# A change to a kernel

A Trainium2 kernel in Tile. Each change is traced through the code before it is run; then its result is given, and at the end why.

## The inputs

From the reference program:

~~~python
D_MODEL = 1024
BATCH = 1
SEQ = 512
DEPTH = 1
D_MIX = 2 * D_MODEL
D_ML = D_MIX // 2
N_ML_HEADS = 4
ML_HEAD_DIM = D_ML // N_ML_HEADS
QK_CONV = 4
ML_CHUNK = 128
D_CV = D_MIX - D_ML
CV_KERNEL = 31
N_IN = 2 * D_ML + D_ML + D_ML + 2 * N_ML_HEADS + 2 * D_CV
D_FF = ((8 * D_MODEL // 3 + 127) // 128) * 128
FFN_KERNEL = 3
N_MOD = 6
EPS = 1e-6
kernel_name = "hymba_style_mlstm_conformer_convffn_block"
_drawn_inputs = setup_inputs
def setup_inputs(seed: int = 0) -> dict:
    key = jax.random.key(seed)
    ks = jax.random.split(key, 24)
    def nrm(k, shape, scale):
        return jax.random.normal(k, shape, jnp.float32) * scale
    def gain(k, shape):
        return 1.0 + nrm(k, shape, 0.05)
    Ly = DEPTH
    fbias = jnp.linspace(3.0, 6.0, N_ML_HEADS, dtype=jnp.float32)[None, :] + nrm(ks[9], (Ly, N_ML_HEADS), 0.1)
    return {
        "x": nrm(ks[0], (BATCH, SEQ, D_MODEL), 1.0),
        "c": nrm(ks[1], (BATCH, D_MODEL), 1.0),
        "ada_w": nrm(ks[2], (Ly, D_MODEL, N_MOD * D_MODEL), 0.5 * D_MODEL ** -0.5),
        "ada_b": nrm(ks[3], (Ly, N_MOD * D_MODEL), 0.02),
        "mix_pre_g": gain(ks[4], (Ly, D_MODEL)),
        "mix_post_g": gain(ks[5], (Ly, D_MODEL)),
        "w_in": nrm(ks[6], (Ly, D_MODEL, N_IN), D_MODEL ** -0.5),
        "qk_conv_w": nrm(ks[7], (Ly, QK_CONV, 2 * D_ML), QK_CONV ** -0.5),
        "qk_conv_b": nrm(ks[8], (Ly, 2 * D_ML), 0.02),
        "igate_b": nrm(ks[10], (Ly, N_ML_HEADS), 0.1),
        "fgate_b": fbias,
        "ml_norm_g": gain(ks[11], (Ly, D_ML)),
        "cv_dw_w": nrm(ks[12], (Ly, CV_KERNEL, D_CV), CV_KERNEL ** -0.5),
        "cv_dw_b": nrm(ks[13], (Ly, D_CV), 0.02),
        "cv_ln_g": gain(ks[14], (Ly, D_CV)),
        "cv_ln_b": nrm(ks[15], (Ly, D_CV), 0.02),
        "w_out": nrm(ks[16], (Ly, D_MIX, D_MODEL), D_MIX ** -0.5),
        "ffn_pre_g": gain(ks[17], (Ly, D_MODEL)),
        "ffn_post_g": gain(ks[18], (Ly, D_MODEL)),
        "ffn_up": nrm(ks[19], (Ly, D_MODEL, 2 * D_FF), D_MODEL ** -0.5),
        "ffn_conv_w": nrm(ks[20], (Ly, FFN_KERNEL, 2 * D_FF), FFN_KERNEL ** -0.5),
        "ffn_conv_b": nrm(ks[21], (Ly, 2 * D_FF), 0.02),
        "ffn_down": nrm(ks[22], (Ly, D_FF, D_MODEL), D_FF ** -0.5),
    }
def setup_inputs(seed=0):
    import zlib
    import numpy as np
    out = dict(_drawn_inputs(seed))
    spreads = {}
    factors = {'mix_pre_g': 3.764,
     'mix_post_g': 3.507,
     'qk_conv_b': 64.0,
     'igate_b': 200.0,
     'ml_norm_g': 5.96,
     'cv_dw_b': 6.54,
     'cv_ln_g': 4.35,
     'cv_ln_b': 22.314,
     'ffn_pre_g': 3.004,
     'ffn_post_g': 3.99,
     'ffn_conv_b': 7.391}
    for name, (base, spread) in spreads.items():
        noise = np.random.default_rng([zlib.crc32(name.encode()), seed]).standard_normal(out[name].shape)
        drawn = base * np.exp(spread * noise) if base else spread * noise
        out[name] = __import__('jax').numpy.asarray(drawn.astype(out[name].dtype))
    for name, factor in factors.items():
        out[name] = (out[name] * factor).astype(out[name].dtype)
    return out
~~~

## The kernel

This version passes the check below. Parts that the changes do not touch are left out, as marked.

~~~python
from contextlib import ExitStack, contextmanager
import numpy as np
import concourse.bass as bass
import concourse.tile as tile
from concourse import mybir
from concourse._compat import with_exitstack
from concourse.masks import make_identity
F32 = mybir.dt.float32
F32R = mybir.dt.float32r
BF16 = mybir.dt.bfloat16
AF = mybir.ActivationFunctionType
ALU = mybir.AluOpType
PSUM = bass.MemoryType.PSUM
P = 128
D = 1024
T = 512
KT = D // P
NT = T // P
H = 4
DH = 256
DFF = 2816
NF = DFF // P
# ... lines 23 to 30 left out
RAWS = 2
VEC = {}
# ... lines 33 to 43 left out
def decoder_layer(ctx, tc, w_glu0, x, xT, c, adaT, vecs, w_glu, w_qko, w_v0, w_v, w_out, w_up, w_down, out):
    nc = tc.nc
    V, S, G, PE = nc.vector, nc.scalar, nc.gpsimd, nc.tensor
    const = ctx.enter_context(tc.tile_pool(name="const", bufs=1))
    slots = ctx.enter_context(tc.tile_pool(name="slots", bufs=SLOTS))
    wpool = ctx.enter_context(tc.tile_pool(name="wpool", bufs=WSLOTS))
    raws = ctx.enter_context(tc.tile_pool(name="raws", bufs=RAWS))
    upool = ctx.enter_context(tc.tile_pool(name="upool", bufs=1))
    dram = ctx.enter_context(tc.tile_pool(name="dram", bufs=1, space=bass.MemoryType.DRAM))
    adas = ctx.enter_context(tc.tile_pool(name="adas", bufs=ADAS))
    vpool = ctx.enter_context(tc.tile_pool(name="vpool", bufs=2))
    cvs = ctx.enter_context(tc.tile_pool(name="cvs", bufs=CVS))
    small = ctx.enter_context(tc.tile_pool(name="small", bufs=6))
    psum = ctx.enter_context(tc.tile_pool(name="psum", bufs=1, space=PSUM))
    @contextmanager
    def in_order():
# ... lines 60 to 64 left out
        for ins in traced[a:]:
            if ins.engine in (V.engine, S.engine, G.engine):
# ... lines 67 to 70 left out
    def slot(name, dt=F32):
        return slots.tile([P, T], dt, tag="t", name=name)
    def mmbank(name):
        return psum.tile([P, T], F32, tag="mm", bufs=4, name=name)
    def atbank(name):
        return psum.tile([P, T], F32, tag="at", bufs=2, name=name)
# ... lines 77 to 79 left out
    def cvbank(name):
        return cvpool[0].tile([P, T], F32, tag="cv", name=name)
    ident = const.tile([P, P], F32, name="ident")
    make_identity(nc, ident)
    ones = const.tile([P, P], F32, name="ones")
    V.memset(ones, 1.0)
    tri = const.tile([P, P], F32, name="tri")
    G.affine_select(out=tri, in_=ones, pattern=[[1, P]], compare_op=ALU.is_ge, fill=0.0, base=0, channel_multiplier=-1)
    cmask = const.tile([P, P], F32, name="cmask")
    V.memset(cmask, 0.0)
    G.affine_select(out=cmask, in_=cmask, pattern=[[1, P]], compare_op=ALU.is_ge, fill=1e30, base=0, channel_multiplier=-1)
    zero = const.tile([P, 1], F32, name="zero")
    V.memset(zero, 0.0)
    mhalf = const.tile([P, NT], F32, name="mhalf")
    V.memset(mhalf, -0.5)
    vec = const.tile([P, NVEC], F32, name="vec")
    cb = const.tile([P, D], F32, name="cb")
# ... lines 97 to 99 left out
    xn = [[slot(f"xn{tt}_{hf}") for hf in range(2)] for tt in range(NT)]
# ... lines 101 to 112 left out
    first_silu = const.tile([P, 1], F32, name="first_silu")
    S.activation(first_silu, zero, AF.Silu)
    mod = const.tile([P, 48], F32, name="mod")
# ... lines 116 to 128 left out
    def w_split(src, name, pool=None, tag="w", eng=None):
# ... lines 130 to 134 left out
        (eng or G).tensor_tensor(out=lo[:, :n], in0=src, in1=hi[:, :n].bitcast(F32), op=ALU.subtract)
        return hi, lo
    def w_load(view, name, pool=None, tag="w"):
        n = view.shape[1]
        r = raws.tile([P, 2048], F32, tag="raw", name=name)
# ... lines 140 to 145 left out
    def mm3(ps, a, b, start, stop):
        PE.matmul(ps, a[0], b[0], start=start, stop=False)
        PE.matmul(ps, a[0], b[1], start=False, stop=False)
        PE.matmul(ps, a[1], b[0], start=False, stop=stop)
    def colsum(acc, n, name):
        ps = atbank(name)
# ... lines 152 to 154 left out
    def bcast(col, n, name, bank=atbank):
        ps = bank(name)
# ... lines 157 to 159 left out
    def rms_bcast(ps, n, scale, name, bank=atbank):
# ... lines 161 to 164 left out
        G.tensor_tensor(out=r[:, :m], in0=t[:, :m], in1=mhalf[:, :m], op=ALU.pow)
# ... lines 166 to 170 left out
    def first_load(k):
        r = raws.tile([P, 2048], F32, tag="raw", name=f"ada{k}")
        for i in range(2):
            nc.sync.dma_start(r[:, i * D : (i + 1) * D], adaT[k][:, i * D : (i + 1) * D])
        first.append(r)
# ... lines 176 to 179 left out
    xjunks = [slot(f"xjunk{hf}") for hf in range(2)]
    TURNED = KT // 2
    def x_turn(tt, xs):
        dg = slot(f"dg{tt}")[:, :P]
# ... lines 184 to 187 left out
    xT_ps = [mmbank(f"xT{j}") for j in range(TURNED)]
    rb_ps = atbank("rb")
    last = None
    for tt in range(NT):
        if tt == 2:
            bp1 = const.tile([P, KT], F32, name="bp1")
            V.tensor_scalar(out=bp1, in0=vcols("ada_b", 0, 2 * KT).rearrange("p (j two) -> p j two", two=2)[:, :, 0], scalar1=1.0, scalar2=None,
                            op0=ALU.add)
            g32 = const.tile([P, KT], F32, name="g32")
# ... lines 197 to 200 left out
        if tt == 1:
            S.activation(cb, cps, AF.Silu)
            cspool.__exit__(None, None, None)
            cvpool.append(ctx.enter_context(tc.tile_pool(name="cvpool", bufs=2, space=PSUM)))
# ... lines 205 to 208 left out
        G.tensor_tensor(out=last[:, 1:], in0=last[:, :1], in1=mhalf[:, :1], op=ALU.pow)
    x_turn(NT - 1, last)
    rb = slot("rb_s")
    part = {}
    def ada_sum(k, i):
        if i == 0:
            part[k] = small.tile([P, 2], F32, tag="adap", name=f"adap{k}")
        junk = small.tile([P, D], BF16, tag="junk", bufs=1, name=f"junk{k}_{i}")
        V.scalar_tensor_tensor(out=junk, in0=first[k][:, i * D : (i + 1) * D], scalar=1.0, in1=cb, op0=ALU.mult, op1=ALU.mult,
                               accum_out=part[k][:, i : i + 1])
    for i in range(2):
        ada_sum(0, i)
    xr = [slot(f"xr{j}") for j in range(KT)]
# ... lines 222 to 226 left out
    def u_tiles(name):
        hi = upool.tile([P, KT, T], F32R, tag="uh", name=f"{name}h")
        lo = upool.tile([P, KT, T], F32R, tag="ul", name=f"{name}l")
        return hi, lo, [(hi[:, j, :], lo[:, j, :]) for j in range(KT)]
    _, _, u = u_tiles("u")
# ... lines 232 to 241 left out
    banks0 = [mmbank(f"glu{i}") if i < 4 else atbank(f"glu{i}") if i < 6 else cvbank(f"glu{i}") for i in range(G0)]
    def passes(wk, k, which):
        for a, b in ((0, 0), (1, 0), (0, 1)):
            for i in which:
                PE.matmul(banks0[i], blk(wk, i)[a], u[k][b], start=k == 0 and a == b, stop=False)
    for k in range(KT):
# ... lines 248 to 262 left out
        V.tensor_scalar(out=gs, in0=part[k][:, :1], scalar1=bp1[:, k : k + 1], scalar2=g32[:, k : k + 1], op0=ALU.add, op1=ALU.mult)
        V.tensor_scalar(out=sh, in0=part[k][:, 1:], scalar1=vcol("ada_b", 2 * k + 1), scalar2=None, op0=ALU.add)
# ... lines 265 to 300 left out
        else:
            for i, ps in enumerate(banks0):
                mm3(ps, blk(wk, i), u[k], False, k == KT - 1)
    opening.__exit__(None, None, None)
    for i, ps in enumerate(banks0):
# ... lines 306 to 310 left out
    def glu_gate(i):
        t = slot(f"gt{i}")
# ... lines 313 to 315 left out
    def proj(ps, pieces, off):
        for k in range(KT):
            mm3(ps, blk(pieces, off + k), u[k], k == 0, k == KT - 1)
    for i in range(G0 // 2):
        glu_gate(i)
    for i in range(G0 // 2, KT):
        glu_weights(i)
        for half in range(2):
            ps = mmbank(f"glu{i}_{half}")
# ... lines 325 to 327 left out
    cvw = const.tile([P, CK * KT], F32, name="cvw")
# ... lines 329 to 331 left out
    gz = const.tile([P, NT, 2 * H], F32, name="gz")
    GB = 2 * H
    def make_v(h):
        n = DH + (0 if h else GB)
        wv = []
        for q in range(0, KT, 4):
            r = raws.tile([P, 2048], F32, tag="raw", name=f"wv{h}_{q}")
# ... lines 339 to 343 left out
            else:
                wv += [tuple(w[:, :n] for w in w_split(r[:, i * n : (i + 1) * n], f"wv{h}_{q + i}")) for i in range(4)]
        dt = F32R if h in SPLIT else F32
        va = vpool.tile([P, 2 * T + 8], dt, tag="vh", name=f"v{h}").rearrange("p (c n) -> p c n", c=NT)
        V.tensor_copy(va[:, :, DH:], ones[:, None, :2].to_broadcast([P, NT, 2]))
        vs[h] = [va[:, cc, :] for cc in range(NT)]
        if h in SPLIT:
            vl = [slot(f"vl{h}_{i}", F32R) for i in range(2)]
            vl = [vl[cc // 2][:, (cc % 2) * DH : (cc % 2 + 1) * DH] for cc in range(NT)]
            vs[h] = [(va[:, cc, :], vl[cc]) for cc in range(NT)]
        banks = [mmbank(f"v{h}_{tt}") for tt in range(NT)]
        for tt, ps in enumerate(banks):
            ts = slice(tt * P, (tt + 1) * P)
            for k in range(KT):
                mm3(ps[:, :n], (u[k][0][:, ts], u[k][1][:, ts]), wv[k], k == 0, k == KT - 1)
            if h == 0:
                V.tensor_tensor(out=gz[:, tt, :], in0=ps[:, DH : DH + GB], in1=vcols("gate_b", 0, GB), op=ALU.add)
            S.activation(va[:, tt, :DH], ps[:, :DH], AF.Copy)
            if h in SPLIT:
                V.tensor_tensor(out=vl[tt], in0=ps[:, :DH], in1=va[:, tt, :DH].bitcast(F32), op=ALU.subtract)
            if tt > 1:
                yield
    def pair(z, hi, lo):
# ... lines 367 to 369 left out
    def conv4(ps, i, name):
        t = slot(f"{name}c")
        w = lambda tap: vcol("qk_conv_w", tap * 16 + i)
        S.activation(t, ps, AF.Identity, bias=vcol("qk_conv_b", i), scale=w(3))
# ... lines 374 to 377 left out
    ghalf = const.tile([P, KT], F32, name="ghalf")
# ... lines 379 to 383 left out
    def head_load(h):
        pieces = []
        for part in range(3):
            pieces += w_load(w_qko[3 * h + part], f"wqko{h}_{part}")
        heads[h] = (pieces, [], [], [])
    def head_proj(h, i):
        pieces, qs, ks, so = heads[h]
        ps = mmbank(f"qko{h}_{i}")
        proj(ps, pieces, i * KT)
        e = 2 * h + i % 2
        if i < 2:
            qs.append(conv4(ps, e, f"q{h}_{i}"))
        elif i < 4:
            ks.append(conv4(ps, 8 + e, f"k{h}_{i}"))
        else:
            t = slot(f"so{h}_{i}")
            S.activation(t, ps, AF.Tanh, scale=0.5)
            so.append(t)
# ... lines 402 to 404 left out
    def attention(h):
        _, qs, ks, so = heads[h]
# ... lines 407 to 409 left out
        for cc in range(NT):
            n = NS[cc]
            sp = atbank(f"s{h}_{cc}")
            for d in range(2):
                if two:
                    mm3(sp[:, :n], [z[:, cc * P : (cc + 1) * P] for z in ks[d]], [z[:, cc * P :] for z in qs[d]], d == 0, d == 1)
# ... lines 416 to 418 left out
            if two:
                E[h][cc] = pair(E[h][cc], *halves_e[cc])
# ... lines 421 to 424 left out
        hn = [slot(f"hn{h}_{i}") for i in range(2)]
        for tt in range(NT):
            o = atbank(f"o{h}_{tt}")
# ... lines 428 to 445 left out
        G.tensor_tensor(out=dm, in0=dm, in1=dm, op=ALU.mult)
        G.tensor_tensor(out=ssq, in0=ssq, in1=dm, op=ALU.add)
        G.tensor_tensor(out=fac, in0=ssq, in1=mhalf, op=ALU.pow)
# ... lines 449 to 452 left out
        for e in range(2):
            tp = atbank(f"hT{h}_{e}")
# ... lines 455 to 459 left out
            hi, lo = slot(f"hh{h}_{e}", F32R), slot(f"hl{h}_{e}", F32R)
# ... lines 461 to 464 left out
    for _ in make_v(0):
        pass
    def g16(name):
        return const.tile([P, NT, H], F32, name=name)
    fpre = gz[:, :, H : 2 * H]
    fa, fe, fu, fl, fr, lf = (g16(f"g_{i}") for i in ("fa", "fe", "fu", "fl", "fr", "lf"))
    S.activation(fa, fpre, AF.Abs)
    S.activation(fe, fa, AF.Exp, scale=-1.0)
    V.tensor_scalar(out=fu, in0=fe, scalar1=1.0, scalar2=None, op0=ALU.add)
    S.activation(fl, fu, AF.Ln)
    V.reciprocal(fr, fu)
    V.scalar_tensor_tensor(out=fa, in0=fu, scalar=-1.0, in1=fe, op0=ALU.add, op1=ALU.subtract)
    V.tensor_tensor(out=fr, in0=fr, in1=fa, op=ALU.mult)
    V.tensor_tensor(out=fl, in0=fl, in1=fr, op=ALU.subtract)
    V.scalar_tensor_tensor(out=lf, in0=fpre, scalar=0.0, in1=fl, op0=ALU.min, op1=ALU.subtract)
# ... lines 480 to 487 left out
    Ms = const.tile([P, T], F32R, name="Ms")
    V.memset(Ms.bitcast(F32), 0.0)
    rowsel = const.tile([P, H], F32R, name="rowsel")
    V.tensor_tensor(out=rowsel, in0=ident[:, :H], in1=ident[:, LOW : LOW + H], op=ALU.add)
    def make_E(h):
        mb = atbank(f"Mb{h}")
        PE.matmul(mb, rowsel[:, h : h + 1].to_broadcast([P, P]), Ms, start=True, stop=True)
        md = slot(f"Md{h}")
# ... lines 496 to 507 left out
    fps = atbank("fcum")
# ... lines 509 to 515 left out
    aps = atbank("aT")
    for tt in range(NT):
        PE.matmul(aps[:H, tt * P : (tt + 1) * P], ga[:, tt, :], ident, start=True, stop=True)
    Mr = slot("Mr")[:H, :]
# ... lines 520 to 523 left out
    mps = atbank("mtok")
# ... lines 525 to 534 left out
    gains = const.tile([P, 4 * KT], F32, name="gains")
    rows_d = [dram.tile([D], F32, tag=f"row{i}", name=f"row_d{i}") for i in range(4)]
    def send_rows(a, n, queue=nc.scalar):
        ps = mmbank(f"gT{a}") if a == KT else atbank(f"gT{a}")
        PE.transpose(ps[:n, :P], gains[:, a : a + n], ident)
        t = slot(f"gTs{a}")[:, :P]
# ... lines 541 to 543 left out
    def row(i, make, name, queue=nc.scalar):
        rows = make(name) if make is not cvtile else [make(f"{name}r{hf}") for hf in range(2)]
        for hf, r in enumerate(rows):
# ... lines 547 to 557 left out
    def token_factor(sq, name):
# ... lines 559 to 561 left out
        G.tensor_tensor(out=r, in0=t, in1=mhalf[:, :1], op=ALU.pow)
# ... lines 563 to 567 left out
    msq = const.tile([P, 2 * NT], F32, name="msq")
    def wo_rows(hf, g):
        return w_load(w_out[hf, g], f"wo{hf}_{g}")
    mixa = [mmbank(f"mixa{tt}") for tt in range(NT)]
    def mix_first(n):
# ... lines 573 to 575 left out
        for tt, ps in enumerate(mixa):
            mm3(ps, (hy[k][0][:, tok(tt)], hy[k][1][:, tok(tt)]), wo[0][n % 4], n == 0, n == 2 * KT - 1)
    ys = [None] * KT
    ysum = const.tile([P, T], F32, name="ysum")
    ysq = const.tile([P, T], F32, name="ysq")
    last_tap = [None]
    def cv_block(j, behind=None):
        tc.cur_priority += LATER
        cp = cvbank(f"cv{j}")
# ... lines 585 to 587 left out
        for d in range(1, SIDE + 1):
# ... lines 589 to 592 left out
            if side is not None:
                G.tensor_tensor(out=side[:, d:], in0=side[:, d:], in1=t[:, d:], op=ALU.add)
# ... lines 595 to 604 left out
        if side is not None:
            G.tensor_tensor(out=y, in0=y, in1=side, op=ALU.add)
        ys[j] = y
        if j:
# ... lines 609 to 613 left out
            if j > 1:
                G.tensor_tensor(out=ysq, in0=ysq, in1=dl, op=ALU.add)
            G.tensor_tensor(out=ysum, in0=mean_of, in1=y, op=ALU.add)
# ... lines 617 to 619 left out
    def norm_mean():
        tot = cvbank("ytot")
# ... lines 622 to 629 left out
    def norm_sums():
        yr.append(colsum(ysq, T, "ry_s"))
    def norm_rows():
        yb = rms_bcast(yr[0], T, 1.0 / D, "ry", cvbank)
        for j in range(KT):
            V.tensor_tensor(out=ys[j], in0=ys[j], in1=yb, op=ALU.mult)
            S.activation(ys[j], ys[j], AF.Silu, bias=vcol("cv_ln_b", j), scale=vcol("cv_ln_g", j))
            hi, lo = slot(f"yh{j}", F32R), slot(f"yl{j}", F32R)
# ... lines 638 to 640 left out
    for h in range(H - 1):
# ... lines 642 to 656 left out
        if h + 1 in SPLIT:
            for zs in heads[h + 1][1:3]:
                zs[:] = [pair(z, slot(f"qkh{h}", F32R), slot(f"qkl{h}", F32R)) for z in zs]
# ... lines 660 to 665 left out
        for _ in steps:
# ... lines 667 to 693 left out
    for _ in steps:
        pass
    spare.append(upool.tile([P, KT, T], F32, tag="ul", name="spare"))
# ... lines 697 to 703 left out
    mg = [slot(f"mg{tt}") for tt in range(NT)]
    x1 = [[slot(f"x1_{tt}_{hf}") for hf in range(2)] for tt in range(NT)]
# ... lines 706 to 710 left out
    for tt, ps in enumerate(mixa):
        V.tensor_tensor(out=mg[tt], in0=ps, in1=g1r[0], op=ALU.mult)
        sq_sum(ps, msq[:, 2 * tt : 2 * tt + 1], f"mixa{tt}")
    banks = [atbank(f"mixb{tt}") if tt < 2 else cvbank(f"mixb{tt}") for tt in range(NT)]
    for n_, k in enumerate(MIX[:KA]):
        if n_ % 4 == 0:
            wo = wo_rows(1, n_ // 4)
        for tt, ps in enumerate(banks):
            mm3(ps, (hy[k][0][:, tok(tt)], hy[k][1][:, tok(tt)]), wo[n_ % 4], n_ == 0, False)
# ... lines 720 to 723 left out
    HT = T // 2
    u2h = upool.tile([P, 2, KT, HT], F32R, tag="uh", name="u2h")
    u2l = upool.tile([P, 2, KT, HT], F32R, tag="ul", name="u2l")
    uns = {}
    def chain_sums(tt):
        ps = banks[tt]
# ... lines 730 to 734 left out
    def chain_x(tt, r):
        xsq = small.tile([P, 2], F32, tag="xsq", name=f"xsq{tt}")
        for hf, m in enumerate((mg[tt], uns[tt][1])):
            V.scalar_tensor_tensor(out=x1[tt][hf], in0=m, scalar=r, in1=x1[tt][hf], op0=ALU.mult, op1=ALU.add)
            sq_sum(x1[tt][hf], xsq[:, hf : hf + 1], f"x1_{tt}_{hf}")
        for hf, un in enumerate(uns[tt]):
            V.tensor_tensor(out=un, in0=x1[tt][hf], in1=gs2r[hf], op=ALU.mult)
        return token_factor(xsq, f"rf{tt}")
    def chain_u(tt, r):
        for hf, un in enumerate(uns[tt]):
            V.scalar_tensor_tensor(out=un, in0=un, scalar=r, in1=sh2r[hf], op0=ALU.mult, op1=ALU.add)
    turned = {}
    def turn_tile(tt):
        turned[tt] = [atbank(f"xT{tt}_{hf}") for hf in range(2)]
# ... lines 749 to 751 left out
    def turn_out(tt):
        for hf, tp in enumerate(turned[tt]):
            js = slice(NT * hf, NT * (hf + 1))
            part = tp.rearrange("p (j t) -> p j t", j=NT)
            hi, lo = (z[:, tt // 2, js, (tt % 2) * P : (tt % 2 + 1) * P] for z in (u2h, u2l))
            S.activation(hi, part, AF.Copy)
            last_lo[0] = V.tensor_tensor(out=lo, in0=part, in1=hi.bitcast(F32), op=ALU.subtract)
    def mix_last(tt, a, b):
        for n_, k in enumerate(MIX[KA:]):
            if a <= n_ < b:
                mm3(banks[tt], (hy[k][0][:, tok(tt)], hy[k][1][:, tok(tt)]), wo[n_], False, n_ == 2 * KT - KA - 1)
    def raw_up(i):
        r = raws.tile([P, 2048], F32, tag="raw", name=f"wup{i}")
# ... lines 765 to 767 left out
    def up_split(i, r, pool, tag):
        q = len(up_w[i])
        up_w[i].append(w_split(r[:, q * T : (q + 1) * T], f"wup{i}_{q * T}", pool, tag, V))
    NE = 3
    early = []
    def up_half(th, i, only=None):
        for half, ps in enumerate(early[i]):
            if only not in (None, half):
                continue
            for k in range(KT):
                mm3(ps[:, th * HT : (th + 1) * HT], blk(up_w[i], half * KT + k), (u2h[:, th, k, :], u2l[:, th, k, :]), k == 0, k == KT - 1)
    up_w = {0: w_load(w_up[0], "wup0", slots, "t")}
    raw1 = raw_up(1)
    send_rows(KT, 2 * KT, nc.sync)
    gs2r = row(1, cvtile, "gs2", nc.sync)
    sh2r = row(2, cvtile, "sh2", nc.sync)
    raw2 = raw_up(2)
    early += [[mmbank(f"up{i}_{half}") for half in range(2)] for i in range(2)]
    with in_order():
        for tt in range(3):
            mix_last(tt, 0, 2 * KT - KA)
        up_split(1, raw1, slots, "t")
        r = chain_sums(0)
        up_split(1, raw1, slots, "t")
        r = chain_x(0, r)
        chain_u(0, r)
        turn_tile(0)
        mix_last(3, 0, 7)
        r = chain_sums(1)
        up_split(1, raw1, slots, "t")
        r = chain_x(1, r)
        chain_u(1, r)
        turn_out(0)
        turn_tile(1)
        mix_last(3, 7, 2 * KT - KA)
        r = chain_sums(2)
        turn_out(1)
        r = chain_x(2, r)
        up_split(1, raw1, slots, "t")
        chain_u(2, r)
        up_half(0, 0)
        turn_tile(2)
        r = chain_sums(3)
        up_split(2, raw2, wpool, "w")
        r = chain_x(3, r)
        up_split(2, raw2, wpool, "w")
        chain_u(3, r)
        up_half(0, 1)
        up_split(2, raw2, wpool, "w")
        early.append([cvbank(f"up2_{half}") for half in range(2)])
        up_half(0, 2, 0)
        turn_tile(3)
        turn_out(2)
        up_split(2, raw2, wpool, "w")
        turn_out(3)
    up_half(0, 2, 1)
    for i in range(NE):
        up_half(1, i)
    for tt in range(NT):
        for hf in range(2):
            nc.scalar.dma_start(x1_d[tt][hf], x1[tt][hf])
    def halves(z):
        return z.rearrange("p (h t) -> p h t", h=2)
    def conv3(ps, i, name):
        t = cvtile(f"{name}c")
        w = lambda tap: vcol("ffn_conv_w", tap * 44 + i)
        S.activation(t, ps, AF.Identity, bias=vcol("ffn_conv_b", i), scale=w(2))
        for d in range(1, 3):
            V.scalar_tensor_tensor(out=t[:, d:], in0=ps[:, : T - d], scalar=w(2 - d), in1=t[:, d:], op0=ALU.mult, op1=ALU.add)
        return t
    NM = NF // 2
    g2_d = [dram.tile([P, 3 * HT], F32, tag=f"g2d{m}", name=f"g2d{m}") for m in range(NM)]
    t2_d = [dram.tile([P, T], F32, tag=f"t2d{m}", name=f"t2d{m}") for m in range(NM)]
    pairs = []
    turn, held = [], [False]
    def behind_turn(op):
        if held[0]:
            tc.add_manual_dep(op.ins, turn[-1].ins.name, mybir.DependencyInfo(mybir.DependencyClass.NoSync, mybir.DependencyReason.DATA),
                              reason="order on VectorE")
    def split(src, hi, lo):
        S.activation(hi, src, AF.Copy)
        behind_turn(V.tensor_tensor(out=lo, in0=src, in1=hi.bitcast(F32), op=ALU.subtract))
    def form_sums(m, F):
        a11, a21, a12, a22 = (F[:, b * HT : (b + 1) * HT] for b in range(4))
        s1, s2 = ysum[:, :HT], ysum[:, HT:]
        s4 = ysq[:, (m % 2) * HT : (m % 2 + 1) * HT]
        V.tensor_tensor(out=s1, in0=a21, in1=a22, op=ALU.add)
# ... lines 855 to 868 stand in the diff
    own_d = [dram.tile([P, 4 * T], F32, tag=f"own{m}", name=f"own{m}") for m in range(SPILLED)]
    B11, B21, B12, B22 = ([(u2h[:, th, kh * NT + k, :], u2l[:, th, kh * NT + k, :]) for k in range(NT)] for th, kh in ((0, 0), (0, 1), (1, 0), (1, 1)))
    tforms = {n: [] for n in ("t1", "t2", "t3", "t4")}
    def flat(z):
        return z.rearrange("p k t -> p (k t)")
    def token_forms(j):
        full = {}
        for n, th, kh in (("b12", 1, 0), ("b11", 0, 0), ("b22", 1, 1), ("b21", 0, 1)):
            ks = slice(kh * NT + 2 * j, kh * NT + 2 * j + 2)
            full[n] = slot(f"{n}_{j}")
            G.tensor_tensor(out=full[n], in0=flat(u2h[:, th, ks, :]).bitcast(F32), in1=flat(u2l[:, th, ks, :]).bitcast(F32), op=ALU.add)
        b11, b12, b21, b22 = (full[n] for n in ("b11", "b12", "b21", "b22"))
        V.tensor_tensor(out=b22, in0=b22, in1=b12, op=ALU.subtract)
        V.tensor_tensor(out=b12, in0=b12, in1=b11, op=ALU.subtract)
        V.tensor_tensor(out=b11, in0=b22, in1=b11, op=ALU.add)
        V.tensor_tensor(out=b21, in0=b21, in1=b11, op=ALU.subtract)
        for n, z in (("t1", b12), ("t3", b22), ("t2", b11), ("t4", b21)):
            hi, lo = slot(f"{n}h{j}", F32R), slot(f"{n}l{j}", F32R)
            split(z, hi, lo)
            tforms[n] += [tuple(y[:, h * HT : (h + 1) * HT] for y in (hi, lo)) for h in range(2)]
    up_raw = []
    def up_load(i, order):
        if not up_raw:
            up_raw.extend(raws.tile([P, 2048], F32, tag="raw", name=f"wups{n}") for n in range(2))
        for q in order:
            nc.sync.dma_start(quarter(up_raw[i % 2], q), quarter(w_up[i], q))
    def quarter(r, b):
        return r[:, b * T : (b + 1) * T]
    def added_split(src, name):
        hi, lo = (wpool.tile([P, T], F32R, tag="w", name=f"{name}{n}") for n in "hl")
        S.activation(hi, src, AF.Copy)
        S.activation(lo, src, AF.Copy, scale=-1.0)
        G.dma_start(lo, src, accum_op=ALU.add)
        return hi, lo
    def form_product(ps, w, b, start, stop):
        for k in range(NT):
            a = tuple(z[:, k * P : (k + 1) * P] for z in w)
            for n, (x, y) in enumerate(((a[0], b[k][0]), (a[0], b[k][1]), (a[1], b[k][0]))):
                PE.matmul(ps, x, y, start=start and k == 0 and n == 0, stop=stop and k == NT - 1 and n == 2, skip_group_check=True)
    sforms = {}
    def first_products(i):
        X, Z, W = mmbank(f"upx{i}"), mmbank(f"upz{i}"), atbank(f"upw{i}")
        w = sforms[i]
        form_product(X[:, :HT], w["p1"], B11, True, False)
        form_product(Z[:, :HT], w["p7"], tforms["t3"], True, False)
        form_product(X[:, HT:], w["p5"], tforms["t1"], False, True)
        form_product(W[:, :HT], w["p6"], tforms["t2"], True, True)
        return X, Z, W
    def between(i, X, Z, W):
        p15, u2 = slot(f"p15_{i}"), slot(f"u2_{i}")[:, :HT]
        S.activation(p15[:, HT:], X[:, HT:], AF.Copy)
        S.activation(p15[:, :HT], W[:, :HT], AF.Copy)
        V.tensor_tensor(out=u2, in0=X[:, :HT], in1=p15[:, :HT], op=ALU.add)
        V.tensor_tensor(out=Z[:, :HT], in0=Z[:, :HT], in1=u2, op=ALU.add)
        V.tensor_tensor(out=X[:, HT:], in0=X[:, HT:], in1=u2, op=ALU.add)
        V.tensor_tensor(out=Z[:, HT:], in0=Z[:, :HT], in1=p15[:, HT:], op=ALU.add)
    def last_products_up(X, Z, w):
        form_product(X[:, :HT], w["p2"], B21, False, True)
        form_product(X[:, HT:], w["p3"], B22, False, True)
        form_product(Z[:, :HT], w["p4"], tforms["t4"], False, True)
    def plain_half(ps, pieces, off):
        for k in range(KT):
            mm3(halves(ps), blk(pieces, off + k), (u2h[:, :, k, :], u2l[:, :, k, :]), k == 0, k == KT - 1)
        return ps
    def plain_unit(i):
        if i < NE:
            return early[i]
        if i < 4:
            pieces = w_load(w_up[i], f"wup{i}")
        else:
            r = raws.tile([P, 2048], F32, tag="raw", name=f"wup{i}")
            nc.sync.dma_start(r, w_up[i])
            pieces = [added_split(quarter(r, q), f"wup{i}_{q}") for q in range(4)]
        bank = cvbank if i == SUNITS[0] - 1 else mmbank
        return [plain_half(bank(f"up{i}_{half}"), pieces, half * KT) for half in range(2)]
    def unit_out(i, a, g, F):
        S.activation(g, g, AF.Silu)
        V.tensor_tensor(out=F[:, (i % 2) * T : (i % 2 + 1) * T], in0=a, in1=g, op=ALU.mult)
    def ada_fetch(i):
        r = adas.tile([P, D], F32, tag="ada", name=f"ada_{i}")
        nc.scalar.dma_start(r, adaT[i // 2][:, (i % 2) * D : (i % 2 + 1) * D])
        return r
    def ada_add(i, r):
        junk = small.tile([P, D], BF16, tag="junk", bufs=1, name=f"junk_{i}")
        V.scalar_tensor_tensor(out=junk, in0=r, scalar=1.0, in1=cb, op0=ALU.mult, op1=ALU.mult, accum_out=mod[:, i : i + 1])
    def own_out(m):
        for n, pair in enumerate(pairs[m]):
            for e, z in enumerate(pair):
                nc.scalar.dma_start(own_d[m][:, (2 * n + e) * T : (2 * n + e + 1) * T], z.bitcast(F32))
    g2 = []
    MS = SUNITS[0] // 2
    Fs = {}
    def open_F(m):
        Fs[m] = vpool.tile([P, 2 * T + 8], F32, tag="vh", name=f"F{m}")
# ... lines 963 to 969 stand in the diff
            hi, lo = wpool.tile([P, T], F32R, tag="w", name=f"{name}h"), wpool.tile([P, T], F32R, tag="w", name=f"{name}l")
            split(r[b], hi, lo)
            out[name[:2]] = (hi, lo)
        return out
    def load1(m, q=None):
        if q is None:
            r = wd_raw(m, 1)
            nc.sync.dma_start(r[:, T:], w_down[m][:, T:])
            q = [quarter(r, b) for b in range(4)]
        else:
            for b in range(1, 4):
                nc.sync.dma_start(q[b], quarter(w_down[m], b))
        loaded[m] = q
    def forms1(m):
        t3, b11, b12, b22 = loaded[m]
# ... lines 985 to 995 stand in the diff
            pa, pg = plain_unit(i)
            if m < MS - 1:
                unit_out(i, conv3(pa, i, f"fa{i}"), conv3(pg, NF + i, f"fg{i}"), Fs[m])
            elif i % 2 == 0:
                even = pa, pg
            if i in (3, 4):
                token_forms(i - 3)
        if m < MS - 1:
            form_sums(m, Fs[m])
            form_parts(m, Fs[m])
            own_out(m)
    up_load(2 * MS, (0, 2, 3, 1))
    up_load(2 * MS + 1, range(4))
    def places(i):
        return [quarter(up_raw[i % 2], q) for q in range(4)]
    def weight_form(i, name, z, how=w_split):
        sforms.setdefault(i, {})[name] = how(z, f"wup{i}_{name}")
    def value_part(i, n):
        return added_split(places(i)[n], f"wup{i}_{n}")
    with in_order():
        i = 2 * MS
        fetched = [ada_fetch(40 + n) for n in range(2)]
        a11, a12, a21, a22 = places(i)
        weight_form(i, "p1", a11)
        V.tensor_tensor(out=a11, in0=a11, in1=a21, op=ALU.subtract)
        V.tensor_tensor(out=a21, in0=a21, in1=a22, op=ALU.add)
        weight_form(i, "p7", a11)
        weight_form(i, "p5", a21)
        ea = conv3(even[0], i - 2, f"fa{i - 2}")
        V.tensor_tensor(out=a11, in0=a22, in1=a11, op=ALU.subtract)
        weight_form(i, "p6", a11)
        eg = conv3(even[1], NF + i - 2, f"fg{i - 2}")
        value = [value_part(i + 1, n) for n in range(2)]
        unit_out(i - 2, ea, eg, Fs[MS - 1])
        before = i - 1, conv3(pa, i - 1, f"fa{i - 1}"), pg
        for m in range(MS, NM):
            i, j = 2 * m, 2 * m + 1
            more_to_come = m + 1 < NM
            open_F(m)
            banks = first_products(i)
            if not more_to_come:
                for n in (1, 2):
                    load1(n, [slot(f"wd1_{n}_{b}") for b in range(4)])
            pa = plain_half(cvbank(f"up{j}_0"), value, 0)
            s4 = slot(f"s4_{m}")
            V.tensor_tensor(out=s4, in0=a12, in1=a11, op=ALU.subtract)
            weight_form(i, "p2", a12, added_split)
# ... lines 1043 to 1062 stand in the diff
                load1(0, [slot("wd1_0t"), early_raw[:, :T], early_raw[:, T:], slot("wd1_0b")])
            if m == NM - 1:
                wide = adas.tile([P, D], F32, tag="ada", name="g2r")
                g2.append(row(3, lambda n: [wide[:, :T], wide[:, T:]], "g2"))
            ada = [(40 + 2 * (m - MS) + n, fetched[n]) for n in range(2)] if m < MS + 4 else []
            if more_to_come:
                weight_form(i + 2, "p1", a11)
# ... lines 1070 to 1078 stand in the diff
                value = [value_part(j + 2, 0)]
                V.tensor_tensor(out=a11, in0=a22, in1=a11, op=ALU.subtract)
            if m - 1 < SPILLED:
                own_out(m - 1)
            X, Z, _ = banks
# ... lines 1084 to 1097 stand in the diff
                fetched = [ada_fetch(42 + 2 * (m - MS) + n) for n in range(2)]
            if m == MS + 4:
# ... lines 1100 to 1126 stand in the diff
        nc.sync.dma_start(r[:, :T], w_down[m][:, :T])
        nc.sync.dma_start(r[:, T : 2 * T], w_down[m][:, 3 * T :])
        nc.sync.dma_start(r[:, 2 * T : 3 * T], t2_d[m])
    def forms2(m):
# ... lines 1131 to 1167 stand in the diff
            for which in ("p1", "p5", "p7", "p6"):
                prod1(m, which)
    for which in ("p1", "p5", "p6", "p7"):
        for m in range(M1, NM):
            prod1(m, which)
        if which == "p1":
            sp1 = [slot(f"sp1_{q}") for q in range(2)]
            for q in range(2):
                S.activation(sp1[q], p1[q], AF.Copy)
        elif which == "p5":
            sp5 = [slot(f"sp5_{q}") for q in range(2)]
            for q in range(2):
                S.activation(sp5[q], p5[q], AF.Copy)
        elif which == "p6":
            su = [slot(f"su_{q}") for q in range(2)]
            for q in range(2):
                V.tensor_tensor(out=su[q], in0=p6[q], in1=sp1[q], op=ALU.add)
            for q in range(2):
                V.tensor_tensor(out=p5[q], in0=p5[q], in1=su[q], op=ALU.add)
        else:
            for q in range(2):
                V.tensor_tensor(out=p7[q], in0=p7[q], in1=su[q], op=ALU.add)
            for q in range(2):
                turn.append(V.tensor_tensor(out=sp5[q], in0=p7[q], in1=sp5[q], op=ALU.add))
    def prod2(m, which, q):
        a12, a22, s4 = g2[m]
        ps, form, w = {"p2": (p1, a12, "b2"), "p3": (p5, s4, "b4"), "p4": (p7, a22, "t4")}[which]
        a, b = part(form, q), w2[m][w]
        for i, (x, y) in enumerate(((a[0], b[0]), (a[0], b[1]), (a[1], b[0]))):
            PE.matmul(ps[q], x, y, start=False, stop=m == NM - 1 and i == 2, skip_group_check=True)
    for q in range(2):
        sq_sum(sp5[q], fsq[:, 2 * (2 + q) + 1 : 2 * (2 + q) + 2], f"c22_{q}")
    for q in range(2):
        V.tensor_tensor(out=sp5[q], in0=sp5[q], in1=g2r[1], op=ALU.mult)
    xrs = []
    for m in range(NM):
        if m >= G2A:
            held[0] = m > G2A
            g2[m] = forms_g2(m)
        held[0] = m >= G2A
        w2[m] = forms2(m)
        if M2 - NT <= m < M2:
            tt = m - M2 + NT
            xrs.append([cvtile(f"xr{tt}_{hf}") if tt < 2 else slot(f"xr{tt}_{hf}") for hf in range(2)])
            for hf in range(2):
                nc.sync.dma_start(xrs[tt][hf], x1_d[tt][hf])
        if m + 3 < NM:
            load2(m + 3)
        if m + 5 < NM:
            load_g2(m + 5)
        if 0 < m < M2:
            for which in ("p2", "p3", "p4"):
                for n in (0, 1) if m == 1 else (m,):
                    for q in range(2):
                        prod2(n, which, q)
    def last_products(tt):
        for which in ("p2", "p3") if tt < 2 else ("p4",):
            for m in range(M2, NM):
                prod2(m, which, tt % 2)
    def last(tt, hf):
        if tt >= 2:
            return p7[tt % 2] if hf == 0 else sp5[tt % 2]
        return (p5 if hf else p1)[tt]
    def last_square(tt, hf):
        sq_sum(last(tt, hf), fsq[:, 2 * tt + hf : 2 * tt + hf + 1], f"dn{tt}_{hf}")
    scaled = {(2 + q, 1): sp5[q] for q in range(2)}
    def last_scale(tt, hf):
        scaled[tt, hf] = m = slot(f"fo{tt}_{hf}")
        V.tensor_tensor(out=m, in0=last(tt, hf), in1=g2r[hf], op=ALU.mult)
    def last_factor(tt):
        return token_factor(fsq[:, 2 * tt : 2 * tt + 2], f"ro{tt}")
    def last_out(tt, r, hf):
        m = scaled[tt, hf]
        V.scalar_tensor_tensor(out=m, in0=m, scalar=r, in1=xrs[tt][hf], op0=ALU.mult, op1=ALU.add)
        (nc.scalar if hf else nc.sync).dma_start(out[tok(tt), hf * T : (hf + 1) * T], m)
    with in_order():
        last_products(2)
        last_products(3)
        last_square(2, 0)
        r2 = last_factor(2)
# ... lines 1248 to 1271 left out
def _layout(i):
# ... lines 1273 to 1292 left out
    parts = [vecs[n] if n in vecs else vec(f(n)[0]) for n in VEC]
# ... lines 1294 to 1296 left out
    return {
# ... lines 1298 to 1302 left out
        "vecs": c_(np.concatenate(parts, 1)),
# ... lines 1304 to 1308 left out
        "w_up": tiles(f("ffn_up")[0], [b * DFF + j * P for j in range(NF) for b in range(2)], 2),
        "w_down": c_(f("ffn_down")[0].reshape(NF // 2, 2, P, 2, T).transpose(0, 2, 1, 3, 4).reshape(NF // 2, P, 4, T)[:, :, [2, 0, 1, 3]]
                     .reshape(NF // 2, P, 2 * D)),
    }
def kernel(**inputs):
# ... lines 1314 to 1317 left out
    for name, a in _layout(inputs).items():
        arrays[f"in_{name}"] = a
        args.append(nc.dram_tensor(f"in_{name}", a.shape, mybir.dt.from_np(a.dtype), kind="ExternalInput").ap())
# ... lines 1321 to 1327 left out
~~~

## The check

Each version is built for the chip and then run in the instruction-level simulator with its race detector on. The run must end, and the outputs must be finite and agree with the reference within bounds. A version can fail by a data race, a semaphore race, a deadlock, NaN or inf, wrong values, a read of memory that it has not written, or a refusal by the build. The simulator fills memory that was never written with NaN and refuses most reads of bytes that still belong to an earlier tile. Tile gives a tile its slot at its first write; tiles of one tag take their slots in the order in which the code first writes them, while other ready work may be reordered; a deadlock over slots is found when the kernel is built. The race detector takes semaphore waits and drains, with what follows from them, as order. Queue order serves between TensorE's matmuls and transposes, except in the row-tile case below; on another engine it does not order a compute instruction's write after an earlier compute instruction's read, whatever the distance. It also counts as data races, when nothing orders them, two engines on one PSUM bank and 32-partition quadrant, reads included; two matmuls from different row tiles of one tiling mode into one bank and quadrant; and two Pool instructions in which different Q7 cores both read or both write the same 16 partitions, the cores being counted from each operand's start partition. A wait on an engine's compute instruction covers its earlier compute instructions. Most reads of SBUF or PSUM bytes last written under another tensor's name are refused, padding included.

## Change 1, to the kernel above

~~~diff
--- before.py
+++ after.py
@@ -855,14 +855,18 @@
         V.tensor_tensor(out=a21, in0=a11, in1=a21, op=ALU.subtract)
         V.tensor_tensor(out=s2, in0=s1, in1=a11, op=ALU.subtract)
         V.tensor_tensor(out=s4, in0=a12, in1=s2, op=ALU.subtract)
-    def form_parts(m, F):
+    def form_highs(m, F):
         pairs.append([(slot(f"fh{m}_{n}", F32R), slot(f"fl{m}_{n}", F32R)) for n in range(2)])
         for (hi, _), z in zip(pairs[m], (F[:, :T], ysum)):
             S.activation(hi, z, AF.Copy)
         nc.scalar.dma_start(g2_d[m][:, :T], F[:, T : 2 * T])
         nc.scalar.dma_start(g2_d[m][:, T:], ysq[:, (m % 2) * HT : (m % 2 + 1) * HT])
+    def form_lows(m, F):
         for (hi, lo), z in zip(pairs[m], (F[:, :T], ysum)):
             V.tensor_tensor(out=lo, in0=z, in1=hi.bitcast(F32), op=ALU.subtract)
+    def form_parts(m, F):
+        form_highs(m, F)
+        form_lows(m, F)
     SUNITS = tuple(range(8, NF, 2))
     SPILLED = 4
     ORDER = [*range(SPILLED, NM), *range(SPILLED)]
@@ -963,7 +967,7 @@
     w_down = [w_down[m] for m in ORDER]
     loaded = {}
     def wd_raw(m, n):
-        return raws.tile([P, 2048], F32, tag="raw", name=f"wd{n}_{m}") if m % 4 < 2 else more[:, m % 2, :]
+        return raws.tile([P, 2048], F32, tag="raw", name=f"wd{n}_{m}") if (m - 3) % 4 < 2 else more[:, m % 2, :]
     def parts(r, names):
         out = {}
         for name, b in names:
@@ -985,11 +989,42 @@
         V.tensor_tensor(out=t3, in0=b22, in1=b12, op=ALU.subtract)
         V.tensor_tensor(out=b12, in0=b12, in1=b11, op=ALU.subtract)
         V.tensor_tensor(out=b22, in0=b22, in1=b12, op=ALU.subtract)
-    def parts1(m):
-        r = loaded.pop(m)
-        w1[m] = parts(r, [(f"b1_{m}", 1), (f"t1_{m}", 2), (f"t3_{m}", 0), (f"t2_{m}", 3)])
-        nc.sync.dma_start(t2_d[m], r[3])
+    def part_b(m):
+        w1[m] = {"b1": added_split(loaded[m][1], f"b1_{m}")}
+    def parts1(m, a=0, b=3):
+        r = loaded.pop(m) if b == 3 else loaded[m]
+        names = [] if m in w1 else [(f"b1_{m}", 1)]
+        names += [(f"t1_{m}", 2), (f"t3_{m}", 0), (f"t2_{m}", 3)][a:b]
+        w1[m] = w1.get(m, {}) | parts(r, names)
+        if b == 3:
+            nc.sync.dma_start(t2_d[m], r[3])
     w1 = {}
+    again = {}
+    def reload(m):
+        again[m] = [(slot(f"fh{m}_{n}b", F32R), slot(f"fl{m}_{n}b", F32R)) for n in range(2)]
+        for n, pair in enumerate(again[m]):
+            for e, z in enumerate(pair):
+                G.dma_start(z.bitcast(F32), own_d[m][:, (2 * n + e) * T : (2 * n + e + 1) * T])
+    M1 = NM - 2
+    M2 = NM - 3
+    fsq = const.tile([P, 2 * NT], F32, name="fsq")
+    def load_g2(m):
+        nc.sync.dma_start(kept[:, m % 5, :], g2_d[ORDER[m]])
+    def part(form, q):
+        return tuple(z[:, q * P : (q + 1) * P] for z in form)
+    def halves_of(pair):
+        return [tuple(z[:, h * HT : (h + 1) * HT] for z in pair) for h in range(2)]
+    def prod1(m, which):
+        (a11, s3), (s1, s2) = (halves_of(z) for z in pairs[m])
+        ps, form, w = {"p1": (p1, a11, "b1"), "p5": (p5, s1, "t1"), "p7": (p7, s3, "t3"), "p6": (p6, s2, "t2")}[which]
+        for q in range(2):
+            mm3(ps[q], part(form, q), w1[m][w], m == 0, m == NM - 1)
+    def opening_products(m):
+        for which in ("p1", "p5", "p7", "p6"):
+            if m == 1 and which == "p7":
+                prod1(0, "p6")
+            if m or which != "p6":
+                prod1(m, which)
     for m in range(MS):
         open_F(m)
         for i in (2 * m, 2 * m + 1):
@@ -1043,20 +1078,22 @@
             weight_form(i, "p4", a22)
             bj, ba, bg = before
             bg = conv3(bg, NF + bj, f"fg{bj}")
-            weight_form(i, "p3", s4, added_split)
+            weight_form(i, "p3", s4)
             if more_to_come:
                 for n, q in ((i, 2), (i, 0), (j, 0), (i, 3), (j, 1), (i, 1)):
                     up_load(n + 2, (q,))
             unit_out(bj, ba, bg, Fs[m - 1])
             gate = [value_part(j, 2)]
             form_sums(m - 1, Fs[m - 1])
+            between(i, *banks)
             if not more_to_come:
                 forms1(0)
-            between(i, *banks)
             gate.append(value_part(j, 3))
             if more_to_come:
                 up_load(j + 2, (2, 3))
-            form_parts(m - 1, Fs[m - 1])
+            form_highs(m - 1, Fs[m - 1])
+            if more_to_come:
+                form_lows(m - 1, Fs[m - 1])
             if m == NM - 2:
                 send_rows(3 * KT, KT)
                 early_raw = adas.tile([P, D], F32, tag="ada", name="wd1_0")
@@ -1070,9 +1107,14 @@
                 V.tensor_tensor(out=a11, in0=a11, in1=a21, op=ALU.subtract)
                 V.tensor_tensor(out=a21, in0=a21, in1=a22, op=ALU.add)
             else:
+                part_b(0)
+            va = conv3(pa, j, f"fa{j}")
+            if not more_to_come:
                 parts1(0)
                 forms1(1)
-            va = conv3(pa, j, f"fa{j}")
+                part_b(1)
+                for n in (3, 4):
+                    load1(n)
             if more_to_come:
                 weight_form(i + 2, "p7", a11)
                 weight_form(i + 2, "p5", a21)
@@ -1084,14 +1126,14 @@
             last_products_up(X, Z, sforms[i])
             pg = plain_half(cvbank(f"up{j}_1"), gate, 0)
             vx, vz = conv3(X, i, f"fa{i}"), conv3(Z, NF + i, f"fg{i}")
+            if not more_to_come:
+                parts1(1, 0, 2)
             if more_to_come:
                 weight_form(i + 2, "p6", a11)
                 value.append(value_part(j + 2, 1))
             for n, r in ada[:1]:
                 ada_add(n, r)
             unit_out(i, vx, vz, Fs[m])
-            if not more_to_come:
-                parts1(1)
             for n, r in ada[1:]:
                 ada_add(n, r)
             if m < MS + 3:
@@ -1100,27 +1142,39 @@
                 ada_done(40, 48)
                 gain(3, 40, "ffn_post_g")
             before = j, va, pg
+        more = upool.tile([P, 2, 2048], F32, tag="uh", name="wdmore")
+        kept = upool.tile([P, 5, 3 * HT], F32, tag="ul", name="g2kept")
+        load1(5)
         bj, ba, bg = before
-        unit_out(bj, ba, conv3(bg, NF + bj, f"fg{bj}"), Fs[NM - 1])
-        form_sums(NM - 1, Fs[NM - 1])
-        form_parts(NM - 1, Fs[NM - 1])
+        bg = conv3(bg, NF + bj, f"fg{bj}")
+        p1 = [atbank(f"p1_{q}") for q in range(2)]
+        p5 = [mmbank(f"p5_{q}") for q in range(2)]
+        p6 = [cvbank(f"p6_{q}") for q in range(2)]
+        p7 = [mmbank(f"p7_{q}") for q in range(2)]
+        opening_products(0)
+        part_b(2)
+        parts1(1, 2)
+        opening_products(1)
+        forms1(2)
+        unit_out(bj, ba, bg, Fs[NM - 1])
+        parts1(2)
+        opening_products(2)
+        for m in range(3, 6):
+            forms1(m)
+            part_b(m)
+            parts1(m)
+            load1(m + 3)
+            if m == 3:
+                form_lows(NM - 2, Fs[NM - 2])
+            elif m == 4:
+                form_sums(NM - 1, Fs[NM - 1])
+                form_parts(NM - 1, Fs[NM - 1])
+            if m > 4:
+                reload(m - 5)
+                load_g2(m - 5)
+            for which in ("p1", "p5", "p7", "p6"):
+                prod1(m, which)
     g2r = g2[0]
-    def reload(m):
-        pairs.append([(slot(f"fh{m}_{n}b", F32R), slot(f"fl{m}_{n}b", F32R)) for n in range(2)])
-        for n, pair in enumerate(pairs[-1]):
-            for e, z in enumerate(pair):
-                G.dma_start(z.bitcast(F32), own_d[m][:, (2 * n + e) * T : (2 * n + e + 1) * T])
-    pairs = pairs[SPILLED:]
-    g2_d = [g2_d[m] for m in ORDER]
-    M1 = NM - 2
-    M2 = NM - 3
-    fsq = const.tile([P, 2 * NT], F32, name="fsq")
-    p1 = [atbank(f"p1_{q}") for q in range(2)]
-    p5 = [mmbank(f"p5_{q}") for q in range(2)]
-    p6 = [cvbank(f"p6_{q}") for q in range(2)]
-    p7 = [mmbank(f"p7_{q}") for q in range(2)]
-    more = upool.tile([P, 2, 2048], F32, tag="uh", name="wdmore")
-    kept = upool.tile([P, 5, 3 * HT], F32, tag="ul", name="g2kept")
     def load2(m):
         r = wd_raw(m + NM, 2)
         loaded[m] = [quarter(r, b) for b in range(3)]
@@ -1131,37 +1185,25 @@
         r = loaded.pop(m)
         behind_turn(V.tensor_tensor(out=r[2], in0=r[0], in1=r[2], op=ALU.subtract))
         return parts(r, [(f"b2_{m}", 0), (f"b4_{m}", 1), (f"t4_{m}", 2)])
-    def load_g2(m):
-        nc.sync.dma_start(kept[:, m % 5, :], g2_d[m])
     def forms_g2(m):
         r = kept[:, m % 5, :]
         h, l, s = slot(f"g2h{m}", F32R), slot(f"g2l{m}", F32R), slot(f"s4{m}", F32R)
         split(r[:, :T], h, l)
         split(r[:, T:], s[:, :HT], s[:, HT:])
         return [(h[:, :HT], l[:, :HT]), (h[:, HT:], l[:, HT:]), (s[:, :HT], s[:, HT:])]
-    def part(form, q):
-        return tuple(z[:, q * P : (q + 1) * P] for z in form)
-    def halves_of(pair):
-        return [tuple(z[:, h * HT : (h + 1) * HT] for z in pair) for h in range(2)]
-    def prod1(m, which):
-        (a11, s3), (s1, s2) = (halves_of(z) for z in pairs[m])
-        ps, form, w = {"p1": (p1, a11, "b1"), "p5": (p5, s1, "t1"), "p7": (p7, s3, "t3"), "p6": (p6, s2, "t2")}[which]
-        for q in range(2):
-            mm3(ps[q], part(form, q), w1[m][w], m == 0, m == NM - 1)
     G2A = 3
     w2, g2 = {}, {}
-    for m in range(SPILLED):
-        reload(m)
-    for m in range(NM):
-        if m > 1:
-            forms1(m)
-            parts1(m)
+    for m in range(6, NM):
+        forms1(m)
+        parts1(m)
+        if m - 5 < SPILLED:
+            reload(m - 5)
         if m + 3 < NM:
             load1(m + 3)
         else:
             load2(m + 3 - NM)
-        if m < 5:
-            load_g2(m)
+        if m < NM - 1:
+            load_g2(m - 5)
         if m >= NM - G2A:
             g2[m - NM + G2A] = forms_g2(m - NM + G2A)
         if m < M1:
~~~

### Trace

1. The hunks, in order.
- `form_parts` is divided into `form_highs` (two `fh` slots, two DMAs to `g2_d`) and `form_lows` (two `fl` slots).
- `wd_raw` shifts its choice between the raws pool and `more` to `(m - 3) % 4 < 2`.
- `parts1` gains bounds `a, b`, and `part_b` is new. `reload` fills a new dictionary `again`. `load_g2`, `part`, `halves_of`, `prod1`, `M1`, `M2` and `fsq` move up, and `opening_products` is new.
- In the unit loop, "p3" goes through `w_split`, `between` precedes `forms1(0)`, and the last trip gets `part_b`, `load1(3)`, `load1(4)` and `parts1(1, 0, 2)`.
- After the unit loop, `more`, `kept` and the banks p1, p5, p6, p7 are opened inside the ordered block. Products 0 to 5 of the down projection run there.
- `pairs = pairs[SPILLED:]` and `g2_d = [g2_d[m] for m in ORDER]` are removed, and the later loop starts at 6.

2. Constants. `NF` is 22, so `NM` is 11. `SUNITS` starts at 8, so `MS` is 4. `SPILLED` is 4, so `ORDER` is 4, 5, 6, 7, 8, 9, 10, 0, 1, 2, 3. `w_down = [w_down[m] for m in ORDER]` still stands, so `load1(0)` fetches the weights of block 4. The w_down index is therefore a position in `ORDER`, while `pairs` is appended in block order 0 to 10.

3. Which activations does `prod1(0, ...)` take? The line is `(a11, s3), (s1, s2) = (halves_of(z) for z in pairs[m])`. Before, `pairs` had lost its first four entries and gained the reloads at its end, so index 0 was block 4 and index 7 was reloaded block 0. Now no line slices `pairs`, and `reload` stores in `again[m]` instead. `load_g2` did get its correction, `g2_d[ORDER[m]]`; `prod1` did not. No printed line outside `reload` reads `again`.

4. By hand: position 0 multiplies block 0's forms by block 4's weights. Position 5 multiplies block 5 by block 9, and position 10 multiplies block 10 by block 3. No index error arises, since `pairs` has eleven entries once `form_parts(NM - 1, ...)` has run at m = 4, and the first use of entry 10 comes after that. Every position is mispaired, so the four products p1, p5, p6, p7 would be finite and wrong.

5. The same line also alters tile lifetimes. `pairs[0..3]` are sixteen tiles of `slots`, tag "t". Before, their last reader was `own_out`, and they were freed by its DMAs. Now `prod1(0..3)` reads them as well, so they stay held from their forming until the down products. Can the pool hold them?

6. When can `prod1(0, "p1")` run? It writes `atbank("p1_0")`, whose tag also serves `upw20`, written earlier in code. It also needs `w1[0]["b1"]`, made by `part_b(0)`, whose ScalarE and GpSimd instructions lie in the ordered block after `form_highs(9, ...)`. The code of `in_order` is partly left out, but its printed test takes V, S and G instructions, and the passing code depends on it. Even without it, tag order alone puts upw20 before p1_1 in the "at" banks, and puts upx20 and upz20 before p5.

7. Slots of tag "t" live at that moment:
- `pairs[0]` to `pairs[8]`: 9 × 4 = 36, none yet read by `prod1`.
- `fh9_0` and `fh9_1` from `form_highs(9, ...)`: 2. The `fl` tiles come later.
- `tforms`: four names × two j × hi and lo = 16, read by unit 20 in `first_products` and `last_products_up`.
- `wd1_1_*` and `wd1_2_*`, written by `load1(n, [slot(...)])` at the top of the last trip: 8, still to be read by `forms1` and `parts1`.

That is 62. The `tforms` t1, t2 and t3 may already be finished if `first_products(20)` ran, which leaves t4's 4. A floor therefore has to be taken at an earlier point.

8. Correction to the count, taken at the point just before `first_products(20)` can finish: its p6 form is made after `form_parts(8)` in the ordered stream, so 36 pair slots and all 16 `tforms` are live, 52 in all. The eight `wd1` slots are written later in code than that, so they are not required at this point. After `first_products(20)`, t1 to t3 release 12 slots, and the `wd1` slots (8) and `fh9` (2) come in: 36 + 4 + 8 + 2 = 50, plus p15_20 and u2_20 in passing. The peak to satisfy is thus at least 52, with `s4_9`, `p15_18` and `u2_18` beside it for parts of the trip. The earlier version needed 20 + 16 = 36 at the same place, plus those few.

9. Is `SLOTS` at least 52? Its line is left out. A bound from printed tiles, per partition:
- raws: 2 × 8192 = 16384.
- upool: two tags × 8 × 512 × 4 = 32768.
- vpool: 2 × 1032 × 4 = 8256.
- wpool at 2048 each: `make_v` keeps eight hi and lo pieces for all four token tiles, so 16 tiles = 32768. This takes wpool as the default pool, which the call in `w_split` leaves to an unseen line.
- adas: `early_raw` and `wide` together, 8192.
- const: cb 4096, ysum, ysq and Ms 6144, ident, ones, tri and cmask 2048, with vec, cvw, mod and gains beyond.
- small: junk 2048. cvs: at least a few 2048 tiles, four being taken, 8192.

The sum is about 120900 bytes of roughly 208 KiB = 212992 usable with a DMA scratch of 16 KiB, as the Trainium skill's SBUF page states. That leaves about 92000 bytes, or 44 slots. This lies under 52, so sixteen more held slots likely do not fit.

10. The cycle, then: a later slot tile of the unit stream (a pair of block 7 or 8) waits for a release. The oldest holders, `fh0_0` to `fl3_1`, are released only by `prod1(0..3)`. Those wait for the "at" banks behind `upw20` and for `part_b(0)`, both of which are behind the waiting tile. No other order exists, since tiles of one tag are first written in code order. The build would find this.

11. Remaining places. `wd_raw`: m = 3 and 4 take raws, 5 and 6 take `more`, 7 and 8 raws, 9 and 10 `more`. `load2` continues from 11 and 12 in raws, so the alternation holds. `more` is allocated before `load1(5)`, its first user. Both `upool` tags wait for their last readers: u2h and u2l serve `plain_half` and B21, B22, so the tile release orders them.

12. `opening_products`: p6 of position 0 is issued at m == 1, and every start flag is on m == 0, each into its own bank. `load_g2` fills `kept[:, m % 5, :]` for 0 to 4 at m = 5 to 9, before the late reads by `forms_g2`. `parts1(1, 0, 2)` followed by `parts1(1, 2)` covers t1, t3, then t2 and the pop. The "p3" form through `w_split` keeps the same hi and lo split. `again` tiles are written and never read, which is legal.

13. Weighing. The unsliced `pairs[m]` has two consequences. The slot cycle would be met when the kernel is built, before any value exists; the mispaired products would be met only if the pool had room. The bound on `SLOTS` rests partly on pool sizes not printed, which leaves some chance for wrong values. The forecast is a deadlock over slots, with wrong values as the alternative.

Verdict before the run: it deadlocks (chance of passing: 3 in 100).

### Result

The version deadlocked.

~~~text
DeadlockException: Deadlock detected!
Tile s4_8_6218 (needed by I-6219, InstTensorTensor from kernel.py::1076) is waiting for a slot of tag 't' of pool 'slots' (bufs=44); all of that tag's slots are held by fh0_0_4579, fh0_1_4581, fh1_0_4714, fh1_1_4716, fh2_0_4925, fh2_1_4927, fh3_0_5269, fh3_1_5271, fh4_0_5523, fh4_1_5525, fh5_0_5773, fh5_1_5775, fh6_0_6023, fh6_1_6025, fl0_0_4580, fl0_1_4582, fl1_0_4715, fl1_1_4717, fl2_0_4926, fl2_1_4928, fl3_0_5270, fl3_1_5272, fl4_0_5524, fl4_1_5526, fl5_0_5774, fl5_1_5776, fl6_0_6024, fl6_1_6026, t1h0_4694, t1h1_4823, t1l0_4695, t1l1_4824, t2h0_4702, t2h1_4831, t2l0_4703, t2l1_4832, t3h0_46 [cut]
If the tiles on a line above must be live at the same time, raise bufs= for their tag or give some of them another tag.
  line 1364, in kernel: with tile.TileContext(nc, schedule_with_timeline_sim=True) as tc:
~~~

## Trying a fix

Step 5 found the holders and step 3 the line behind them. The message's 44 slots are fh0_0 to fl6_1, 28, plus likely 16 tforms, its list being cut; s4_8 waits. `prod1` must take block `ORDER[m]`, from `again` where reloaded, leaving blocks 0 to 3 to `own_out`.

~~~diff
--- before.py
+++ after.py
@@ -1016,5 +1016,5 @@
         return [tuple(z[:, h * HT : (h + 1) * HT] for z in pair) for h in range(2)]
     def prod1(m, which):
-        (a11, s3), (s1, s2) = (halves_of(z) for z in pairs[m])
+        (a11, s3), (s1, s2) = (halves_of(z) for z in again.get(ORDER[m], pairs[ORDER[m]]))
         ps, form, w = {"p1": (p1, a11, "b1"), "p5": (p5, s1, "t1"), "p7": (p7, s3, "t3"), "p6": (p6, s2, "t2")}[which]
         for q in range(2):
~~~

Blocks 0 to 3 are released by their DMAs, so s4_8 meets 12 pair slots and 16 tforms. Unit 20 meets about 36, and its products release 12 before the eight wd1 slots are needed. Position 6 finds `pairs[10]`, and positions 7 to 10 find their reloads, so blocks match weights. The hidden risk is a later wait in wpool, whose size is not printed, under the earlier weight splits. A pass is the likelier end. Chance of passing: 88 in 100.

The patched version passed the check.

The pass confirms that all slots are granted and that the values agree with the reference; the patched version was not run on a chip. The patch cures the fault and gives up no part of the change. The forecast's "eight wd1 slots" miscounts: `load1` writes six there, and `wd1_1_0` and `wd1_2_0` are first written in `forms1`. No deadlock over `wpool` came, though its size stayed unseen.

## Why change 1 failed

The check's rule decides the case: tiles of one tag are first written in code order, so no down product can run to free a slot ahead of a waiting tile of the unit loop. Before the change, `pairs = pairs[SPILLED:]` and the reloads appended behind it protected these lines: `own_out` was the last reader of blocks 0 to 3, and each position met its own block's weights.

On a chip. The build stops while the instructions are being ordered, so no program exists and nothing reaches a chip.

The trace in hindsight. Step 3 decided it, with "no line slices `pairs`"; step 5 turned that into held slots. Step 7 is false in counting 8 for "`wd1_1_*` and `wd1_2_*`": `load1` writes only quarters 1 to 3 of each, six tiles, while `wd1_1_0` and `wd1_2_0` get their slots later, at their first write in `forms1`. It also omits `wd1_0t` and `wd1_0b`, which are held by then, so its 62 and the 50 of step 8 come out right only because the two errors cancel. Step 10 is false in "a pair of block 7 or 8": the first waiting tile is `s4_8`, with blocks 0 to 6 held. Step 9's bound of 44 slots rested on left-out pool sizes and a guess at wpool and cvs; the message confirms 44. The mispairing in step 4 was real by the code, though no run reached it; the patched version removes it.

To carry over. When a change deletes a slice or reordering of a list of tiles, check every remaining index into that list: a stale index can give early tiles a late reader, and their slots, counted at each later tile of the tag, may then exceed `bufs`.
